# A change to a kernel

A Trainium2 kernel in raw Bass. Each change is traced through the code before it is run; then its result is given, and at the end why.

## The inputs

From the reference program:

~~~python
D_MODEL = 1024
BATCH = 1
SEQ = 256
DEPTH = 1
CHUNK = 64
RWKV_HEAD_DIM = 64
RWKV_WIDTH = D_MODEL
RWKV_HEADS = RWKV_WIDTH // RWKV_HEAD_DIM
CONV_WIDTH = D_MODEL
CONV_KERNEL = 31
DECAY_LORA = D_MODEL // 16
A_LORA = D_MODEL // 16
V_LORA = D_MODEL // 32
G_LORA = D_MODEL // 8
D_FF = -(-8 * D_MODEL // (3 * 256)) * 256
N_IN_COLS = 3 * RWKV_WIDTH + 2 * CONV_WIDTH + 2 * D_MODEL
RMS_EPS = 1e-6
LN_EPS = 1e-5
GN_EPS = 64e-5
DEPTH_2 = 2
N_MIXERS = 2
N_SSD = (DEPTH_2 + 1) // 2
N_FOX = DEPTH_2 // 2
EPS = 1e-6
SSD_EXPAND = 2
SSD_D_INNER = SSD_EXPAND * D_MODEL
SSD_HEAD_DIM = 64
SSD_HEADS = SSD_D_INNER // SSD_HEAD_DIM
SSD_GROUPS = 4
SSD_HPG = SSD_HEADS // SSD_GROUPS
SSD_STATE = 128
SSD_CONV = 4
SSD_CHUNK = 128
SSD_CONV_DIM = SSD_D_INNER + 2 * SSD_GROUPS * SSD_STATE
SSD_IN_DIM = SSD_D_INNER + SSD_CONV_DIM + SSD_HEADS
FOX_HEAD_DIM = 64
FOX_HEADS = D_MODEL // FOX_HEAD_DIM
FOX_D = FOX_HEADS * FOX_HEAD_DIM
FOX_IN_DIM = 4 * FOX_D + FOX_HEADS
def setup_inputs(seed=0):
    out = dict(first_inputs(seed))
    for name, value in second_inputs(seed + 1).items():
        if name != "x":
            out[name + "_2"] = value
    return out
def setup_inputs(seed=0):
    import zlib
    import numpy as np
    out = dict(_drawn_inputs(seed))
    spreads = {}
    factors = {'decay_w1': 4.08,
     'decay_w2': 4.126,
     'k_k': 2.744,
     'gn_b': 8.0,
     'conv_b': 4.208,
     'conv_ln_b': 8.0,
     'mix_norm_g_2': 6.533,
     'ffn_norm_g_2': 8.0,
     'ssd_conv_b_2': 7.052,
     'ssd_d_2': 145.309,
     'ssd_norm_g_2': 8.0,
     'fox_b_f_2': 12.407,
     'fox_q_norm_g_2': 88.845,
     'fox_k_norm_g_2': 34.262,
     'ffn_conv_b_2': 8.0,
     'final_norm_g_2': 22.673}
    for name, (base, spread) in spreads.items():
        noise = np.random.default_rng([zlib.crc32(name.encode()), seed]).standard_normal(out[name].shape)
        drawn = base * np.exp(spread * noise) if base else spread * noise
        out[name] = __import__('jax').numpy.asarray(drawn.astype(out[name].dtype))
    for name, factor in factors.items():
        out[name] = (out[name] * factor).astype(out[name].dtype)
    return out
~~~

## The kernel

This version passes the check below. Parts that the changes do not touch are left out, as marked.

~~~python
import itertools
from contextlib import ExitStack
import concourse.bass as bass
from concourse import mybir
F32 = mybir.dt.float32
F32R = mybir.dt.float32r
ALU = mybir.AluOpType
ACT = mybir.ActivationFunctionType
AX_X = mybir.AxisListType.X
P = 128
T = 256
D = 1024
KC = D // P
FF = 2816
FC = FF // P
UNIT_COLS = 512
M_PER_UNIT = UNIT_COLS // P
# ... lines 18 to 23 left out
CONV_TAPS, PE_PAIRS = 31, 2
SSD_INNER, SSD_HEADS, SSD_GROUPS, SSD_TAPS = 2048, 32, 4, 4
SSD_Z, SSD_XBC = SSD_INNER // P, (SSD_INNER + 2 * SSD_GROUPS * P) // P
# ... lines 27 to 30 left out
    def __init__(self, name, sources, nkc, k_split=1, dmas=(1, 1), by_k=False):
        self.name, self.sources, self.nkc, self.k_split, self.dmas, self.by_k = name, sources, nkc, k_split, dmas, by_k
# ... lines 33 to 51 left out
def build(nc, a, out):
    ctx = ExitStack()
    with ctx:
        sems = {}
        def sem(name):
            if name not in sems:
                sems[name] = ctx.enter_context(nc.semaphore(name))
            return sems[name]
        def sb(name, shape, dt=F32):
            return ctx.enter_context(nc.sbuf_tensor(name, shape, dt))
        raw = [sb(f"raw{i}", [P, KC, UNIT_COLS]) for i in range(2)]
        w_hi = [sb(f"w_hi{i}", [P, KC, P], F32R) for i in range(M_PER_UNIT)]
        w_lo = [sb(f"w_lo{i}", [P, KC, P], F32R) for i in range(M_PER_UNIT)]
        x_res = sb("x_res", [P, KC, T])
        x_hi_base = nc.sbuf_base
        x_hi = sb("x_hi", [P, KC, T], F32R)
        x_lo = sb("x_lo", [P, KC, T], F32R)
        sub_base = nc.sbuf_base
        sub = sb("sub", [P, 12, T])
        arena_base = nc.sbuf_base
        pj = sb("pj", [P, 96, T])
        ident = sb("ident", [P, P])
        ones = sb("ones", [P, P])
        blk = sb("blk", [P, P])
        tri = sb("tri", [P, P])
# ... lines 77 to 82 left out
        rstd = sb("rstd", [P, T])
# ... lines 84 to 86 left out
        heads_col = sb("heads_col", [SSD_HEADS, 4])
        fox_g = sb("fox_g", [P, 4])
        keep = sb("keep", [P, 4 * KC])
        d_skip = sb("d_skip", [P, SSD_Z])
        d_rows = sb("d_rows", [P, SSD_HEADS])
# ... lines 92 to 156 left out
        z_t, xbc, y_ssd = pj[:, 0:16, :], pj[:, 16:40, :], pj[:, 40:56, :]
        x_gain = pj[:, 40:48, :]
        xdt = pj[:, 56:72, :].rearrange("p a b -> p (a b)").rearrange("p (c f) -> p c f", c=2)
        x_hi_plain = nc.alloc_sbuf_tensor_at("x_hi_plain", [P, KC * T], F32, offset=x_hi_base)
        x_lo_plain = nc.alloc_sbuf_tensor_at("x_lo_plain", [P, KC * T], F32, offset=x_hi_base + KC * T * 4)
        xdt_end = x_lo_plain[:, :]
        NATT = 6
        att = [pj[:, t:t + 2, :].rearrange("p a b -> p (a b)").rearrange("p (h l) -> p h l", l=P) for t in (80, 82, 72, 74, 76, 78)]
        cbm = pj[:, 84:88, :].rearrange("p a b -> p (a b)").rearrange("p (c g l) -> p c g l", c=2, g=SSD_GROUPS)
        st_ssd = pj[:, 88:96, :].rearrange("p a b -> p (a b)")
        conv_in = [sub[:, i, :] for i in range(4)]
        dt_z, dt_e, dt, acs = (sub[0:SSD_HEADS, i, :] for i in (8, 9, 10, 11))
        tok_heads = sb("tok_heads", [P, 5, SSD_HEADS])
        da_end = small[:, 0:P]
# ... lines 171 to 177 stand in the diff
        yz_lo = nc.alloc_sbuf_tensor_at("yz_lo", [P, SSD_Z, T], F32R, offset=arena_base + 16 * T * 4)
        q_t, k_t, v_t, gate_t = (pj[:, 8 * i:8 * i + 8, :] for i in range(4))
        o_fox = v_t
        o_hi, o_lo = act_hi[:, 0:KC, :], act_hi[:, KC:2 * KC, :]
        fox_tmp = pj[:, 32:40, :]
# ... lines 183 to 203 left out
        pb = [ctx.enter_context(nc.psum_tensor(f"pb{i}", [P, 512], F32)) for i in range(8)]
# ... lines 205 to 209 left out
        acs_dram = nc.dram_tensor("acs_dram", [3, SSD_HEADS, P], F32, kind="Internal").ap()
        sub_in = nc.dram_tensor("sub_in", [P, RWKV_HEADS * T // 4], F32, kind="Internal").ap()
        bonus_dram = nc.dram_tensor("bonus_dram", [RWKV_HEADS, T], F32, kind="Internal").ap()
# ... lines 213 to 215 left out
        def cols(ap, first):
            v = ap.rearrange("(k p) n -> p k n", p=P)
            return lambda u: [(c, v[:, :, bass.ds(first + UNIT_COLS * u + c.start, HALF)]) for c in halves]
# ... lines 219 to 221 left out
        def k_split(ap, nkc, parts):
# ... lines 223 to 238 left out
        L = {}
        order = []
        def layer(name, sources, nkc, **kw):
            L[name] = Layer(name, sources, nkc, **kw)
            order.append(L[name])
# ... lines 244 to 249 left out
        layer("v", cols(w_in, 2 * D), [KC] * 2)
        layer("ug", cols(w_in, 3 * D), [KC] * 4)
        layer("z", cols(w_in, 5 * D), [KC] * 4)
        layer("conv_out", cols(a["w_conv_out"][0], 0), [KC] * 2)
        layer("rwkv_out", cols(a["w_rwkv_out"][0], 0), [KC] * 2)
        layer("w_out", cols(a["w_out"][0], 0), [KC] * 2)
# ... lines 256 to 262 stand in the diff
        layer("fox_qk", cols(a["fox_w_in_2"][0], 0), [KC] * 4)
        layer("fox_v", k_halves(a["fox_w_in_2"][0][:, 2 * D:3 * D], [KC], 1), [KC] * 2, by_k=True)
        layer("fox_g", cols(a["fox_w_in_2"][0], 3 * D), [KC] * 2)
        layer("fox_out", cols(a["fox_w_out_2"][0], 0), [KC] * 2)
        layer("up2", gate_up(up2[1][:, 0:FF], up2[1][:, FF:2 * FF]), [KC] * 11)
# ... lines 268 to 273 stand in the diff
            ly.landed, ly.free = ([], []), ([], [])
            for u in range(len(ly)):
                s = unit % 2
                for half in range(2):
# ... lines 278 to 284 stand in the diff
                item += M_PER_UNIT
                if u % ly.k_split == ly.k_split - 1:
                    evac += M_PER_UNIT
# ... lines 288 to 294 stand in the diff
                with eng.Fori(lead // 2, lead // 2 + pairs) as i:
                    for p in range(2):
                        body(2 * i + p, p, False)
            for u in range(lead + 2 * pairs if pairs else 0, n):
# ... lines 299 to 301 left out
        BANKS = M_PER_UNIT
# ... lines 303 to 307 left out
        def pe_layer(pe, ly, hi, lo, in_ready, in_base, hook=None, after_two=None, halfway=None, spread=None, before_last=None):
            def body(u, p, last):
# ... lines 310 to 317 left out
                        pe.wait_ge(sem("evac_done"), ly.evac0 + m + 1)
# ... lines 319 to 324 left out
                                pe.wait_ge(sem("w_lo_ready"), ly.item0 + m + 1)
# ... lines 326 to 331 left out
                if spread and isinstance(u, int) and u == 0:
# ... lines 333 to 339 left out
                        pe.wait_ge(sem("evac_done"), ly.evac0 + m + 1)
                        pe.wait_ge(sem("w_lo_ready"), ly.item0 + m + 1)
# ... lines 342 to 353 left out
                    for m in range(done):
                        if m == 2:
                            spread()
                        for k in (nk - 2, nk - 1):
                            mm = products(m, k)
# ... lines 359 to 364 stand in the diff
                        if before_last and isinstance(u, int) and (u, m, k) == (0, 0, nk - 1):
                            before_last()
                        if isinstance(u, int) and u < ly.k_split and m == 0:
                            pe.wait_ge(sem(in_ready), in_base + k0 + k + 1)
                        o = pb[m][:, 0:T]
                        pe.matmul(o, w_hi[m][:, k, :], hi[:, k0 + k, :], start=first and k == 0, stop=False)
# ... lines 371 to 391 left out
        def act_head(act, ly, u, p, m):
            s = (ly.u0 + p) % 2
            nk = ly.nkc[u] if isinstance(u, int) else KC
            if m % (M_PER_UNIT // 2) == 0:
                half = m // (M_PER_UNIT // 2)
                act.wait_ge(sem(f"landed{s}{half}"), nth(ly, u, p, ly.landed[half]))
            if ly.name == "lora_in" and m == 2:
                act.wait_ge(sem("lora_steps"), 5)
            act.wait_ge(sem("block_done"), ly.item0 + M_PER_UNIT * u + m + 1)
            act.activation(piece(ly, u, w_hi[m], nk, m), raw_piece(ly, u, s, nk, m), ACT.Copy).then_inc(sem("w_hi_ready"), 1)
# ... lines 402 to 407 stand in the diff
        SPREAD = ("up0", "ssd_z")
        BRANCH_ADDS, TREE_ADDS, TILE_ADDS = 4, 2, 6
# ... lines 410 to 428 left out
        def act_layer(act, ly, hook=None, lead=0, nxt=None, begin=None):
# ... lines 430 to 437 left out
        def dve_layer(dve, ly, out_block, hook=None, rest_last=False, nxt=None, begin=None, lead=0):
# ... lines 439 to 453 left out
        def par_col(name, i):
            c = col[name]
            return par[:, c + i:c + i + 1] if isinstance(i, int) else par[:, bass.ds(c + i, 1)]
# ... lines 457 to 461 left out
            def go(self, ins):
                ins.then_inc(self.sem, 1)
                self.n += 1
            def sync(self):
                self.eng.wait_ge(self.sem, self.n)
            def link(self, ins):
                self.go(ins)
                self.sync()
        X_BASE = {0: 0, 1: 4 * KC, 2: 5 * KC, 3: 6 * KC, 4: 7 * KC, "fox": 8 * KC, 5: 9 * KC}
# ... lines 471 to 496 left out
        def _(sp):
            sp.dma_start(x_tok, a["x"][0].rearrange("(c p) d -> p c d", p=P)).then_inc(sem("x_loaded"), 16)
            load_params(sp, range(1), "par_first", slice(0, PAR_SHARE))
            for ly in order:
                s0 = ly.u0 % 2
                def body(u, p, last):
                    s = (ly.u0 + p) % 2
                    nk = ly.nkc[u] if isinstance(u, int) else KC
                    for half in range(2):
                        parts = ly.sources(u)[half:half + 1] if ly.by_k else [x for x in ly.sources(u) if x[0].start // HALF == half]
                        if not parts:
                            continue
                        if not isinstance(u, int):
# ... lines 510 to 515 stand in the diff
                if ly.name == "down0":
                    sp.wait_ge(sem("w_lo_ready"), L["up0"].item1)
                    sp.dma_start(dt_w, a["ssd_w_in_2"][0].rearrange("(k p) n -> p k n", p=P)[:, :, 5120:5120 + SSD_HEADS]).then_inc(sem("dt_w_loaded"), 16)
                if ly.name == "down1":
                    sp.wait_ge(sem("w_lo_ready"), L["up1"].item1)
                    sp.dma_start(fox_w, a["fox_w_in_2"][0].rearrange("(k p) n -> p k n", p=P)[:, :, 4 * D:4 * D + FOX_HEADS]).then_inc(sem("small_loaded"), 16)
                if ly.name == "down2":
                    sp.dma_start(gain_last, a["final_norm_g_2"].rearrange("(a d) -> a d", a=1).broadcast_to([P, D])).then_inc(sem("small_loaded"), 16)
                if ly.name == "conv_out":
                    for i, name in enumerate(("ssd_dt_bias_2", "ssd_a_log_2")):
                        sp.dma_start(heads_col[:, i:i + 1], a[name][0].rearrange("(h a) -> h a", a=1)).then_inc(sem("small_loaded"), 16)
                    sp.dma_start(heads_col[0:FOX_HEADS, 2:3], a["fox_b_f_2"][0].rearrange("(h a) -> h a", a=1)).then_inc(sem("small_loaded"), 16)
                    for h in range(2):
                        for i, name in enumerate(("fox_q_norm_g_2", "fox_k_norm_g_2")):
                            sp.dma_start(fox_g[64 * h:64 * h + 64, i:i + 1], a[name][0].rearrange("(d a) -> d a", a=1)).then_inc(sem("small_loaded"), 16)
# ... lines 531 to 537 left out
                        sp.dma_start(w2[rows, D * i:D * i + D], a[n][0]).then_inc(sem("small_loaded"), 16)
                else:
                    units(sp, ly, body)
            for i in range(4):
                c, b = divmod(i, 2)
                half = slice(UNIT_COLS * b, UNIT_COLS * b + UNIT_COLS)
# ... lines 544 to 547 left out
        def _(pool):
# ... lines 549 to 580 left out
            def add(i, j):
# ... lines 582 to 603 left out
            for h in range(2):
                src = bonus_dram.rearrange("(a m h) t -> h a m t", a=1, h=2)[h]
# ... lines 606 to 614 left out
            def decay_piece(i):
                c, hq = divmod(i, 8)
                src = acs_dram[c].rearrange("(a h) l -> a (h l)", a=1)[:, 4 * P * hq:4 * P * hq + 4 * P]
# ... lines 618 to 624 left out
            pool.wait_ge(sem("abs_ready"), 1)
# ... lines 626 to 628 left out
            pool.wait_ge(sem("acs_ready"), 2)
            pool.dma_start(acs_dram[0:2].rearrange("c h l -> h c l"), acs.rearrange("h (c l) -> h c l", c=2)).then_inc(sem("sub_dma"), 16)
            pool.wait_ge(sem("sub_dma"), ACS_OUT)
            for i in range(NATT):
                decay_piece(i)
            pool.wait_ge(sem("da_ready"), 1)
            pool.dma_start(acs_dram[2], acs_exp).then_inc(sem("sub_dma"), 16)
            pool.wait_ge(sem("sub_dma"), ACS_OUT + 16)
# ... lines 637 to 643 stand in the diff
                if i - NATT + 2 < SSD_Z // 2:
                    skip_pair(i - NATT + 2)
# ... lines 646 to 650 left out
            pool.dma_start(key_bias[1].rearrange("p h k -> p (h k)"), flat.broadcast_to([P, FOX_HEADS * T])).then_inc(sem("sub_dma"), 16)
            pool.wait_ge(sem("sub_dma"), 176)
            for o, i in ((key_bias[0], key_bias[1][:, :, 0:P]), (key_bias[1][:, :, P:T], key_bias[1][:, :, P:T])):
                link(pool.affine_select(out=o, in_=i, compare_op=ALU.is_ge, fill=MASKED, base=0,
                                        pattern=[[0, FOX_HEADS], [-1, P]], channel_multiplier=1))
                pool.nop().then_inc(sem("key_bias_ready"), 1)
            silu_tiles(L["up2"], 2)
        @block.scalar
        def _(act):
# ... lines 660 to 689 left out
            def mix_keep(i, tiles):
                for k in tiles:
                    first = L["rk"].evac0 + KC * i if i < 2 else L["v"].evac0
                    act.wait_ge(sem("evac_done"), first + k + 1 + BANKS)
                    act.activation(slot((R, K, V)[i])[:, k, :], unmixed[i][:, k, :], ACT.Copy,
                                   scale=keep[:, KC * i + k:KC * i + k + 1]).then_inc(sem("mix_kept"), 1)
# ... lines 696 to 715 left out
            def lora_pair_evac(first):
                for j in (first, first + 1):
                    act.wait_ge(sem("lora2_done"), j + 1)
                    for f, dst, bias in ((0, W, "decay_w0"), (1, A, "a_0")):
                        bank = pb[4 + 2 * (j % 2) + f]
                        go(act.activation(slot(dst)[:, 2 * j, :], bank[:, 0:T], ACT.Sigmoid, bias=par_col(bias, 2 * j)))
                        act.activation(slot(dst)[:, 2 * j + 1, :], bank[:, T:2 * T], ACT.Sigmoid,
                                       bias=par_col(bias, 2 * j + 1)).then_inc(sem("lora_ready"), 1)
# ... lines 724 to 730 left out
            def v_stages(u, m):
# ... lines 732 to 742 left out
                if i == 3:
                    sync()
                    act.wait_ge(sem("lora_ready"), 8)
                    for k in range(KC):
                        act.activation(rate_tmp[:, k, :], slot(A)[:, k, :], ACT.Identity, scale=par_col("k_a", k),
                                       bias=keep[:, 3 * KC + k:3 * KC + k + 1]).then_inc(sem("mix_kept"), 1)
# ... lines 749 to 761 left out
            def tap_weights(q, first, last):
                for s in range(first, last):
                    for c in range(2):
# ... lines 765 to 767 left out
                        act.activation(diag[n % NDIAG], ident2[:, :], ACT.Copy,
                                       scale=par_col("conv_dw_pe", 2 * (CONV_TAPS * q + CONV_TAPS - 1 - s) + c)).then_inc(sem("tap_ready"), 1)
            def gate_half(h):
                act.wait_ge(sem("evac_done"), L["ug"].evac0 + BANKS + KC + 4 * h + 4)
# ... lines 772 to 851 left out
                    act.wait_ge(sem("evac_done"), L["z"].evac0 + BANKS + KC)
# ... lines 853 to 883 left out
            act.wait_ge(sem("evac_done"), L["z"].evac1 + BANKS)
# ... lines 885 to 917 left out
                    act.wait_ge(sem("evac_done"), first + k + 1 + BANKS)
# ... lines 919 to 933 left out
            def ffn(n, up, down, nxt=None, down_hook=None):
                src = g_tile if n == 0 else c_tile
                def sig(u, m):
                    if n == 0:
                        act.wait_ge(sem("evac_done"), up.evac0 + M_PER_UNIT * u + m + 1 + BANKS)
# ... lines 939 to 942 left out
                    act.wait_ge(sem("evac_done"), up.evac0 + M_PER_UNIT * u + m + 3 + BANKS)
# ... lines 944 to 984 left out
            def z_sigmoids(u):
                act.wait_ge(sem("evac_done"), L["ssd_z"].evac0 + M_PER_UNIT * (u + 1) + BANKS)
                q = slice(M_PER_UNIT * u, M_PER_UNIT * (u + 1))
                act.activation(z_t[:, q, :], z_t[:, q, :], ACT.Silu).then_inc(sem("z_silu"), 1)
            def z_hook(u, m):
                if m == 1 and u:
                    z_sigmoids(u - 1)
# ... lines 992 to 1023 stand in the diff
            def square(q):
                act.wait_ge(sem("y_out_ssd"), 8 + q + 1)
                if q >= 4:
                    act.wait_ge(sem("yz_sum"), q // 2 - 1)
                act.activation(sub[:, 2 * (q % 4):2 * (q % 4) + 2, :], y_ssd[:, 2 * q:2 * q + 2, :], ACT.Square).then_inc(sem("yz_sq"), 1)
            def roots(groups):
# ... lines 1030 to 1033 left out
                for g in groups:
                    act.activation(sub[:, 8 + g, :], sub[:, 8 + g, :], ACT.Exp, scale=-0.5).then_inc(sem("yz_root"), 1)
# ... lines 1036 to 1038 left out
                    act.activation(yz_hi[:, m, :], y_ssd[:, m, :], ACT.Copy).then_inc(sem("yz_hi_ready"), 1)
            def state_copy(g):
                act.wait_ge(sem("st_done"), g + 1)
# ... lines 1042 to 1054 stand in the diff
                if i in STATE_AFTER:
                    state_copy(STATE_AFTER.index(i))
                if i == 10:
                    act.wait_ge(sem("evac_done"), L["ssd_z"].evac1 + BANKS)
# ... lines 1059 to 1096 left out
                act.wait_ge(sem("evac_done"), blocks + BANKS)
# ... lines 1098 to 1105 left out
                    act.wait_ge(sem("abs_ready"), 2)
                    link(act.activation(dt_e[0:FOX_HEADS, :], dt_e[0:FOX_HEADS, :], ACT.Exp, scale=-1.0))
                    act.activation(dt_e[0:FOX_HEADS, :], dt_e[0:FOX_HEADS, :], ACT.Ln, bias=1.0).then_inc(sem("log_ready"), 1)
# ... lines 1109 to 1126 left out
                act.wait_ge(sem("evac_done"), L["fox_g"].evac0 + BANKS + O_GROUP * (g + 1))
# ... lines 1128 to 1173 left out
        def _(dve):
            ch = Chain(dve, "dve_chain")
            go, sync, link = ch.go, ch.sync, ch.link
            stt, tt, ts = dve.scalar_tensor_tensor, dve.tensor_tensor, dve.tensor_scalar
# ... lines 1178 to 1181 left out
                    ALU.mult, ALU.subtract).then_inc(sem("x_lo_ready"), 1)
# ... lines 1183 to 1192 left out
                    tt(o, pb[m][:, 0:T], rstd[:, :], ALU.mult).then_inc(sem("evac_done"), 1)
                return out_block
            for i in range(BANKS):
                dve.nop().then_inc(sem("evac_done"), 1)
# ... lines 1197 to 1239 left out
                dve.wait_ge(sem("evac_done"), L["lora_in"].evac0 + BANKS + 2 + i + 1)
# ... lines 1241 to 1359 left out
                    tt(o, z_bank(j), rstd[:, :], ALU.mult).then_inc(sem("evac_done"), 1)
# ... lines 1361 to 1401 left out
                    tt(lo[:, k, :], slot(src)[:, k, :], hi[:, k, :].bitcast(F32), ALU.subtract).then_inc(sem("x_lo_ready"), 1)
# ... lines 1403 to 1450 left out
                tt(o, o, pb[m][:, 0:T], ALU.mult).then_inc(sem("evac_done"), 1)
# ... lines 1452 to 1474 left out
                tt(z, z, pb[m][:, 0:T], ALU.mult).then_inc(sem("evac_done"), 1)
                dve.wait_ge(sem("evac_done"), L["rwkv_out"].evac0 + M_PER_UNIT * u + m + 1 + BANKS)
# ... lines 1477 to 1489 left out
                    dve.tensor_copy(tile(src, j), pb[m][:, 0:T]).then_inc(sem("evac_done"), 1)
                    if j == KC - 1:
                        dve.wait_ge(sem("evac_done"), L["down0" if i else "w_out"].evac1 + BANKS)
                        tt(sub[:, j, :], tile(src, j), tile(src, j), ALU.mult).then_inc(sem("osq_last"), 1)
                return out_block
            def post_norm(i, n, src, name, nxt):
# ... lines 1496 to 1498 left out
                def scale(k):
                    go(stt(tile(src, k), tile(src, k), par_col(name, k), rstd[:, :], ALU.mult, ALU.mult))
                def add(k):
# ... lines 1502 to 1528 left out
                        tt(g_tile[m], pb[m][:, 0:T], rstd[:, :], ALU.mult).then_inc(sem("evac_done"), 1)
# ... lines 1530 to 1533 left out
                        tt(a_tile[m - 2], pb[m][:, 0:T], s_tile[m - 2], ALU.mult).then_inc(sem("evac_done"), 1)
# ... lines 1535 to 1548 left out
                                dve.wait_ge(sem("evac_done"), up.evac0 + M_PER_UNIT * u + m + 1 + BANKS)
# ... lines 1550 to 1561 left out
                dve.nop().then_inc(sem("evac_done"), 1)
# ... lines 1563 to 1569 left out
            def gain_in(n):
                name, o = NORMS[n]
                for k in range(KC):
                    ts(x_gain[:, k, :], x_res[:, k, :], par_col(name, o + k), None, ALU.mult).then_inc(sem("gain_ready"), 1)
            def z_gain(u, m):
                if (u, m) == (1, 0):
                    gain_in(2)
# ... lines 1577 to 1584 stand in the diff
                dve.wait_ge(sem("xbc_conv"), M_PER_UNIT * u + m + 1)
                tt(conv_in[m], pb[m][:, 0:T], rstd[:, :], ALU.mult).then_inc(sem("evac_done"), 1)
                if m >= 2:
                    xbc_taps(u, 2 * (m - 2))
            def xbc_taps(u, first):
# ... lines 1590 to 1624 stand in the diff
                tt(xdt[:, c, 512 * b:512 * b + 512].rearrange("p (h d) -> p h d", d=HEAD),
                   pb[i % 2][:, :].rearrange("p (h d) -> p h d", d=HEAD),
                   tok_heads[:, 2 + c, 8 * b:8 * b + 8].unsqueeze(2).broadcast_to([P, 8, HEAD]), ALU.mult).then_inc(sem("xdt_ready"), 1)
                if c == 0:
                    dve.wait_ge(sem("xdt_ready"), b + 1)
                    tt(xdt_end[:, 512 * b:512 * b + 512].rearrange("p (h d) -> p h d", d=HEAD),
# ... lines 1631 to 1642 stand in the diff
                for m in range(4 * g, 4 * g + 4):
                    stt(y_ssd[:, m, :], y_ssd[:, m, :], par_col("ssd_norm_g_2", m), sub[:, 8 + g, :], ALU.mult, ALU.mult).then_inc(sem("yn_ready"), 1)
# ... lines 1645 to 1655 left out
            for i in range(17):
# ... lines 1657 to 1662 left out
                if i < 16:
                    c, hq = divmod(i, 8)
# ... lines 1665 to 1667 left out
                if i >= 1:
                    c, hq = divmod(i - 1, 8)
# ... lines 1670 to 1672 left out
                    src = pb[2 + (i - 1) % 2][:, 0:T].rearrange("p (m l) -> p m l", l=P)
# ... lines 1674 to 1726 left out
                    dve.wait_ge(sem("narrow_done"), 2)
# ... lines 1728 to 1732 left out
                    stt(dt_e[0:nh, :], dt_z[0:nh, :], -1.0, dt_z[0:nh, :], ALU.mult, ALU.max).then_inc(sem("abs_ready"), 1)
                if (u, m) == (2, 3):
                    dve.wait_ge(sem("log_ready"), 2)
# ... lines 1736 to 1752 left out
                       ALU.mult).then_inc(sem("evac_done"), M_PER_UNIT // 2)
            def o_rest(k):
                dve.wait_ge(sem("x_hi_ready"), X_BASE["fox"] + k + 1)
                tt(o_lo[:, k, :], o_fox[:, k, :], o_hi[:, k, :].bitcast(F32), ALU.subtract).then_inc(sem("x_lo_ready"), 1)
# ... lines 1757 to 1790 left out
                    tt(gate_t[:, j, :], pb[5][:, 0:T], rstd[:, :], ALU.mult).then_inc(sem("evac_done"), 1)
# ... lines 1792 to 1825 left out
                        dve.wait_ge(sem("small_loaded"), 16 * 14)
# ... lines 1827 to 1843 left out
        def _(pe):
# ... lines 1845 to 1862 left out
            def turn(o, i):
                n = i.shape[0]
                return pe.transpose(o, i, ident[0:n, 0:n])
# ... lines 1866 to 1911 left out
                    pe.wait_ge(sem("small_loaded"), 16 * 3)
# ... lines 1913 to 1948 left out
                    pe.wait_ge(sem("w_lo_ready"), ly.item0 + j + 1)
                    if j >= 2:
                        pe.wait_ge(sem("evac_done"), ly.evac0 + BANKS + j - 1)
# ... lines 1952 to 1957 left out
                pe.wait_ge(sem("evac_done"), L["z"].evac0 + BANKS + min(last, len(L["z"]) * M_PER_UNIT))
# ... lines 1959 to 1985 left out
            pe.wait_ge(sem("evac_done"), L["ug"].evac1 + BANKS)
# ... lines 1987 to 2083 left out
            def post_squares(i):
# ... lines 2085 to 2090 left out
                mm(pb[7][:, 0:T], ones[:, :], sub[:, KC - 1, :], start=False, stop=True).then_inc(sem("osum_done"), 1)
# ... lines 2092 to 2095 left out
            def narrow_product(w, n, nth):
                pe.wait_ge(sem("gain_ready"), KC * nth)
                for k in range(KC):
                    ins = mm(pb[4][0:n, 0:T], w[:, k, 0:n], x_gain[:, k, :], start=k == 0, stop=k == KC - 1)
                ins.then_inc(sem("narrow_done"), 1)
# ... lines 2101 to 2111 stand in the diff
                    pe.wait_ge(sem("xdt_ready"), i - 1)
                for r in range(4):
                    ins = turn(pb[i % 2][:, P * r:P * r + P], xbc[:, 4 * b + r, P * c:P * c + P])
                ins.then_inc(sem("xs_turned"), 1)
            pe.wait_ge(sem("evac_done"), L["ssd_xbc"].evac1 + BANKS)
# ... lines 2117 to 2131 stand in the diff
                    ins = mm(pb[4 + g][:, 0:T], ones[:, :], sub[:, 4 * (g % 2) + m, :], start=m == 0, stop=m == 3)
                ins.then_inc(sem("yz_sum"), 1)
            def chunk_state(g):
                pe.wait_ge(sem("b_tok_ready"), 1)
                pe.wait_ge(sem("xdt_end_ready"), g + 1)
                pe.wait_ge(sem("cbm_ready"), 2)
                if g >= 2:
                    pe.wait_ge(sem("st_ready"), g - 1)
                mm(pb[6 + g % 2][:, :], b_tok[:, g, :], xdt_end[:, 512 * g:512 * g + 512], start=True, stop=True).then_inc(sem("st_done"), 1)
            def state_product(b):
                pe.wait_ge(sem("heads_ready"), 1)
# ... lines 2143 to 2148 left out
            for i in range(17):
                if i >= 1:
                    j = i - 1
                    c, hq = divmod(j, 8)
# ... lines 2153 to 2155 left out
                    if c == 1:
                        pe.wait_ge(sem("eab_used"), hq // 2 + 1)
                        for i2 in range(2):
                            mm(pb[2 + j % 2][:, P * i2:P * i2 + P], ident[:, :], y_ssd[:, 2 * hq + i2, P:T], start=i2 == 0, stop=False, skip_group_check=True)
                        pe.wait_ge(sem("skip_made"), hq + 1)
                        for i2 in range(2):
                            m = 2 * hq + i2
                            mm(pb[2 + j % 2][:, P * i2:P * i2 + P], skip_diag[m], xbc[:, m, P:T], start=False, stop=False, skip_group_check=True)
                    for r in range(4):
                        h = 4 * hq + r
# ... lines 2166 to 2171 stand in the diff
                    chunk_state(i // 2)
                if i in (3, 5, 7, 9):
# ... lines 2174 to 2184 left out
                    pe.wait_ge(sem("small_loaded"), 16 * 13)
# ... lines 2186 to 2191 left out
                    pe.wait_ge(sem("abs_ready"), 2)
# ... lines 2193 to 2197 left out
                pe.wait_ge(sem("evac_done"), ly.evac0 + BANKS - (2 if u == 0 else 0))
                for m in range(M_PER_UNIT):
                    pe.wait_ge(sem("w_lo_ready"), ly.item0 + M_PER_UNIT * u + m + 1)
# ... lines 2201 to 2219 left out
            pe.wait_ge(sem("evac_done"), L["fox_v"].evac0 + BANKS + M_PER_UNIT)
# ... lines 2221 to 2233 left out
                    pe.wait_ge(sem("evac_done"), L["fox_v"].evac1 + BANKS)
                if i % 2 == 0 and i < FOX_UNITS:
                    j = i // 2
                    pe.wait_ge(sem("w_lo_ready"), gates.item0 + j + 1)
                    pe.wait_ge(sem("evac_done"), gates.evac0 + BANKS + j)
# ... lines 2239 to 2288 left out
                    pe.wait_ge(sem("w_lo_ready"), ly.item0 + M_PER_UNIT * u + m + 1)
# ... lines 2290 to 2323 left out
~~~

## The check

Each version is built for the chip and then run in the instruction-level simulator with its race detector on. The run must end, and the outputs must be finite and agree with the reference within bounds. A version can fail by a data race, a semaphore race, a deadlock, NaN or inf, wrong values, a read of memory that it has not written, or a refusal by the build. The simulator fills memory that was never written with NaN and refuses most reads of bytes that still belong to an earlier tile.

## Change 1, to the kernel above

~~~diff
--- before.py
+++ after.py
@@ -171,7 +171,7 @@
         eab = y_ssd[:, :, P:T]
         dt_w = pj[:, 90, :].rearrange("p (k n) -> p k n", n=SSD_HEADS)
         acs_exp = small[:, P:T]
-        b_tok = x_hi_plain[:, 0:512].rearrange("p (g n) -> p g n", g=SSD_GROUPS)
+        b_tok = sub[:, 4:6, :].rearrange("p a b -> p (a b)").rearrange("p (g n) -> p g n", g=SSD_GROUPS)
         skip_diag = [t[:, P * i:P * i + P] for t in (scan_mask, rs) for i in range(2)]
         skip_diag += [x_hi_plain[:, 512 + P * i:512 + P * i + P] for i in range(SSD_Z - 4)]
         yz_hi = nc.alloc_sbuf_tensor_at("yz_hi", [P, SSD_Z, T], F32R, offset=arena_base + 56 * T * 4)
@@ -256,7 +256,9 @@
         layer("up0", gate_up(a["ffn_w_gate"][0], a["ffn_w_up"][0]), [KC] * 11)
         layer("down0", k_split(a["ffn_w_down"][0], down_kc, 3), down_kc * 2, k_split=3)
         layer("ssd_z", cols(a["ssd_w_in_2"][0], 0), [KC] * 4)
-        layer("ssd_xbc", cols(a["ssd_w_in_2"][0], SSD_INNER), [KC] * 6)
+        XBC_ORDER, XBC_POOL = (4, 5, 0, 1, 2, 3), 3
+        xbc_cols = cols(a["ssd_w_in_2"][0], SSD_INNER)
+        layer("ssd_xbc", lambda u: xbc_cols(XBC_ORDER[u]), [KC] * 6)
         layer("ssd_out", k_split(a["ssd_w_out_2"][0], [8, 8], 2), [8, 8] * 2, k_split=2)
         layer("up1", gate_up(up2[0][:, 0:FF], up2[0][:, FF:2 * FF]), [KC] * 11)
         layer("down1", k_split(down2[0], down_kc, 3), down_kc * 2, k_split=3)
@@ -268,6 +270,8 @@
         layer("down2", k_halves(down2[1], down_kc, 3), down_kc * 2, k_split=3, by_k=True)
         landed = [[0, 0], [0, 0]]
         unit, item, evac = 0, 0, 0
+        POOL_LOW = {}
+        POOL_LOW["ssd_xbc"] = lambda u, last: u - XBC_POOL + 1 if last == M_PER_UNIT else 0
         occupant, kept_by_k = [[None, None], [None, None]], [False, False]
         for ly in order:
             ly.u0, ly.item0, ly.evac0 = unit, item, evac
@@ -278,7 +282,8 @@
                     landed[s][half] += 16 * ly.dmas[half]
                     ly.landed[half].append(landed[s][half])
                     ly.free[half].append(occupant[s][1 if ly.by_k != kept_by_k[s] else half])
-                    occupant[s][half] = ("w_lo_ready", item + M_PER_UNIT // 2 * (half + 1))
+                    last = M_PER_UNIT // 2 * (half + 1)
+                    occupant[s][half] = ("w_lo_ready", item + last, ly.name, POOL_LOW[ly.name](u, last) if ly.name in POOL_LOW else 0)
                     if half:
                         kept_by_k[s] = ly.by_k
                 unit += 1
@@ -288,7 +293,7 @@
             ly.item1, ly.evac1 = item, evac
         def units(eng, ly, body, lead=0):
             n = len(ly)
-            pairs = (n - lead - 2) // 2 if n >= 6 and ly.k_split == 1 else 0
+            pairs = (n - lead - 2) // 2 if n >= 6 and ly.k_split == 1 and ly.name != "ssd_xbc" else 0
             for u in range(lead if pairs else 0):
                 body(u, u % 2, False)
             if pairs:
@@ -359,6 +364,8 @@
                         mm.then_inc(sem("block_done"), 1)
                 for m in range(done, M_PER_UNIT):
                     pe.wait_ge(sem("w_lo_ready"), ly.item0 + M_PER_UNIT * u + m + 1)
+                    if ly.name == "ssd_xbc" and u >= XBC_POOL and m == M_PER_UNIT - 1:
+                        pe.wait_ge(sem("low_ssd_xbc"), u - XBC_POOL + 1)
                     if first:
                         pe.wait_ge(sem("evac_done"), ly.evac0 + M_PER_UNIT * group + m + 1)
                     for k in range(nk):
@@ -402,6 +409,10 @@
         def dve_rest(dve, ly, u, p, m):
             s = (ly.u0 + p) % 2
             nk = ly.nkc[u] if isinstance(u, int) else KC
+            if ly.name == "ssd_xbc" and u >= XBC_POOL and m == M_PER_UNIT - 1:
+                dve.wait_ge(sem("w_lo_ready"), ly.item0 + M_PER_UNIT * u + m)
+                dve.nop().then_inc(sem("w_lo_ready"), 1)
+                return
             dve.wait_ge(sem("w_hi_ready"), ly.item0 + M_PER_UNIT * u + m + 1)
             dve.tensor_tensor(piece(ly, u, w_lo[m], nk, m), raw_piece(ly, u, s, nk, m), piece(ly, u, w_hi[m], nk, m).bitcast(F32),
                               ALU.subtract).then_inc(sem("w_lo_ready"), 1)
@@ -510,6 +521,8 @@
                             sp.wait_ge(sem("w_lo_ready"), ly.item0 + M_PER_UNIT * (u - 2) + M_PER_UNIT // 2 * (half + 1))
                         elif ly.free[half][u]:
                             sp.wait_ge(sem(ly.free[half][u][0]), ly.free[half][u][1])
+                            if ly.free[half][u][3] > 0:
+                                sp.wait_ge(sem(f"low_{ly.free[half][u][2]}"), ly.free[half][u][3])
                         for c, src in parts:
                             dst = raw[s][:, c, :] if ly.by_k else raw[s][:, 0:nk, c]
                             sp.dma_start(dst, src).then_inc(sem(f"landed{s}{half}"), 16)
@@ -637,7 +650,12 @@
             for h in range(2):
                 src = acs_dram[2].rearrange("(a m t) l -> t a m l", a=1, t=2)[h]
                 pool.dma_start(eab[64 * h:64 * h + 64, :, :], src.broadcast_to([64, SSD_Z, P])).then_inc(sem("sub_dma"), 16)
-            pool.wait_ge(sem("evac_done"), L["ssd_xbc"].evac1 + BANKS)
+            ly, m = L["ssd_xbc"], M_PER_UNIT - 1
+            for u in range(XBC_POOL, len(ly)):
+                pool.wait_ge(sem("w_hi_ready"), ly.item0 + M_PER_UNIT * u + m + 1)
+                pool.tensor_tensor(w_lo[m][:, :, :], raw[(ly.u0 + u) % 2][:, :, P * m:P * m + P], w_hi[m][:, :, :].bitcast(F32),
+                                   ALU.subtract).then_inc(sem("low_ssd_xbc"), 1)
+            pool.wait_ge(sem("evac_done"), ly.evac1 + BANKS)
             for i in range(NATT, 16):
                 pool.wait_ge(sem("y_done"), i - NATT + 1)
                 decay_piece(i)
@@ -992,32 +1010,42 @@
             act_layer(act, L["ssd_z"], z_hook, begin=lambda: norm_root(2), nxt=L["ssd_xbc"])
             z_sigmoids(len(L["ssd_z"]) - 1)
             def xbc_hook(u, m):
-                def tile_of(j):
-                    return xbc[:, j, :] if isinstance(j, int) else pj[:, bass.ds(SSD_Z + j, 1), :].rearrange("p a b -> p (a b)")
-                j = M_PER_UNIT * u + m
+                j, t = M_PER_UNIT * u + m, M_PER_UNIT * XBC_ORDER[u] + m
                 act.wait_ge(sem("evac_done"), L["ssd_xbc"].evac0 + j + 1 + BANKS)
-                act.activation(tile_of(j), conv_in[m], ACT.Identity, scale=par_col("ssd_conv_w_2", (SSD_TAPS - 1) * SSD_XBC + j),
-                               bias=par_col("ssd_conv_b_2", j)).then_inc(sem("xbc_begun"), 1)
-                if m == 1 and (not isinstance(u, int) or u):
+                act.activation(xbc[:, t, :], conv_in[m], ACT.Identity, scale=par_col("ssd_conv_w_2", (SSD_TAPS - 1) * SSD_XBC + t),
+                               bias=par_col("ssd_conv_b_2", t)).then_inc(sem("xbc_begun"), 1)
+                if m == 1 and u:
                     xbc_sigmoids(u - 1)
-                if isinstance(u, int) and (u, m) == (0, 1):
-                    step_sizes()
-            def step_sizes():
+                if (u, m) == (0, 1):
+                    step_logs()
+                if (u, m) == (0, 3):
+                    step_decays()
+                if u >= 4 and m % 2 == 0:
+                    differences(2 * (u - 4) + m // 2)
+            def step_logs():
                 log_exp()
                 act.wait_ge(sem("small_loaded"), 16 * 12)
                 go(act.activation(heads_col[:, 3:4], heads_col[:, 1:2], ACT.Exp))
                 act.wait_ge(sem("abs_ready"), 1)
                 link(act.activation(dt_e, dt_e, ACT.Exp, scale=-1.0))
                 act.activation(dt_e, dt_e, ACT.Ln, bias=1.0).then_inc(sem("log_ready"), 1)
+            def step_decays():
                 act.wait_ge(sem("acs_ready"), 2)
                 act.activation(acs_exp, acs[:, P:T], ACT.Exp)
                 act.activation(da_end, acs[:, 0:P], ACT.Exp, scale=-1.0, bias=acs[:, P - 1:P]).then_inc(sem("da_ready"), 1)
             def xbc_sigmoids(u):
                 for i in range(M_PER_UNIT):
-                    j = M_PER_UNIT * u + i
-                    act.wait_ge(sem("xbc_conv"), M_PER_UNIT + j + 1)
-                    t = xbc[:, j, :] if isinstance(u, int) else pj[:, bass.ds(M_PER_UNIT * (u + SSD_Z // M_PER_UNIT) + i, 1), :].rearrange("p a b -> p (a b)")
+                    act.wait_ge(sem("xbc_conv"), M_PER_UNIT + M_PER_UNIT * u + i + 1)
+                    t = xbc[:, M_PER_UNIT * XBC_ORDER[u] + i, :]
                     act.activation(t, t, ACT.Silu).then_inc(sem("xbc_ready"), 1)
+            def differences(i):
+                c, hq = divmod(i, 8)
+                act.wait_ge(sem(f"decay_landed{i % 2}"), 16 * (i // 2 + 1))
+                if i == 0:
+                    act.wait_ge(sem("heads_ready"), 1)
+                for r in range(4):
+                    t, h = att[i % NATT][:, r, :], 4 * hq + r
+                    go(act.activation(t, t, ACT.Relu, scale=-1.0, bias=tok_heads[:, c, h:h + 1]))
             act_layer(act, L["ssd_xbc"], xbc_hook, lead=2, nxt=L["ssd_out"])
             xbc_sigmoids(len(L["ssd_xbc"]) - 1)
             log_exp()
@@ -1042,13 +1070,8 @@
                 act.activation(st_ssd[:, 512 * g:512 * g + 512], pb[6 + g % 2][:, :], ACT.Copy).then_inc(sem("st_ready"), 1)
             STATE_AFTER = (3, 6, 8, 11)
             for i in range(16):
-                c, hq = divmod(i, 8)
-                act.wait_ge(sem(f"decay_landed{i % 2}"), 16 * (i // 2 + 1))
-                if i == 0:
-                    act.wait_ge(sem("heads_ready"), 1)
-                for r in range(4):
-                    t, h = att[i % NATT][:, r, :], 4 * hq + r
-                    go(act.activation(t, t, ACT.Relu, scale=-1.0, bias=tok_heads[:, c, h:h + 1]))
+                if i >= 4:
+                    differences(i)
                 sync()
                 t = att[i % NATT].rearrange("p h l -> p (h l)")
                 act.activation(t, t, ACT.Exp, scale=-1.0).then_inc(sem("att_exp"), 1)
@@ -1577,8 +1600,6 @@
             dve_layer(dve, L["ssd_z"], scaled(lambda j: z_t[:, j, :]), z_gain, begin=lambda: norm_scale(2), nxt=L["ssd_xbc"])
             ly = L["ssd_xbc"]
             n_xbc = SSD_XBC
-            def xbc_tile(j):
-                return xbc[:, j, :] if isinstance(j, int) else pj[:, bass.ds(SSD_Z + j, 1), :].rearrange("p a b -> p (a b)")
             for m in range(M_PER_UNIT):
                 dve.nop().then_inc(sem("xbc_conv"), 1)
             def xbc_block(u, m):
@@ -1590,35 +1611,43 @@
                 for s in range(1, SSD_TAPS):
                     for i in range(2):
                         m = first + i
-                        j = M_PER_UNIT * u + m
-                        t = xbc_tile(j)
+                        j, x = M_PER_UNIT * u + m, M_PER_UNIT * XBC_ORDER[u] + m
+                        t = xbc[:, x, :]
                         if s == 1:
                             dve.wait_ge(sem("xbc_begun"), j + 1)
                         else:
                             dve.wait_ge(sem("xbc_step"), 8 * u + 2 * first + 2 * (s - 2) + i + 1)
-                        stt(t[:, s:T], conv_in[m][:, 0:T - s], par_col("ssd_conv_w_2", (SSD_TAPS - 1 - s) * n_xbc + j), t[:, s:T],
+                        stt(t[:, s:T], conv_in[m][:, 0:T - s], par_col("ssd_conv_w_2", (SSD_TAPS - 1 - s) * n_xbc + x), t[:, s:T],
                             ALU.mult, ALU.add).then_inc(sem("xbc_conv" if s == SSD_TAPS - 1 else "xbc_step"), 1)
             def step_sizes(u, m):
-                if not (isinstance(u, int) and (u, m) == (0, 1)):
-                    return
-                dve.wait_ge(sem("narrow_done"), 1)
-                dve.wait_ge(sem("small_loaded"), 16 * 12)
-                for h in range(2):
-                    go(dve.tensor_copy(d_skip[64 * h:64 * h + 64, :], d_rows[64 * h:64 * h + 64, h::2]))
-                link(tt(dt_z, pb[4][0:SSD_HEADS, 0:T], rstd[0:SSD_HEADS, :], ALU.mult))
-                link(ts(dt_z, dt_z, heads_col[:, 0:1], None, ALU.add))
-                stt(dt_e, dt_z, -1.0, dt_z, ALU.mult, ALU.max).then_inc(sem("abs_ready"), 1)
-                dve.wait_ge(sem("log_ready"), 1)
-                link(stt(dt, dt_z, 0.0, dt_e, ALU.max, ALU.add))
-                link(ts(dt_z, dt, heads_col[:, 3:4], -1.0, ALU.mult, ALU.mult))
-                for c in range(2):
-                    s = slice(c * P, c * P + P)
-                    dve.tensor_tensor_scan(acs[:, s], ones[0:SSD_HEADS, :], dt_z[:, s], 0.0, ALU.mult, ALU.add).then_inc(sem("acs_ready"), 1)
+                if (u, m) == (0, 1):
+                    dve.wait_ge(sem("narrow_done"), 1)
+                    dve.wait_ge(sem("small_loaded"), 16 * 12)
+                    for h in range(2):
+                        go(dve.tensor_copy(d_skip[64 * h:64 * h + 64, :], d_rows[64 * h:64 * h + 64, h::2]))
+                    link(tt(dt_z, pb[4][0:SSD_HEADS, 0:T], rstd[0:SSD_HEADS, :], ALU.mult))
+                    link(ts(dt_z, dt_z, heads_col[:, 0:1], None, ALU.add))
+                    stt(dt_e, dt_z, -1.0, dt_z, ALU.mult, ALU.max).then_inc(sem("abs_ready"), 1)
+                if (u, m) == (0, 3):
+                    dve.wait_ge(sem("log_ready"), 1)
+                    link(stt(dt, dt_z, 0.0, dt_e, ALU.max, ALU.add))
+                    link(ts(dt_z, dt, heads_col[:, 3:4], -1.0, ALU.mult, ALU.mult))
+                    for c in range(2):
+                        s = slice(c * P, c * P + P)
+                        dve.tensor_tensor_scan(acs[:, s], ones[0:SSD_HEADS, :], dt_z[:, s], 0.0, ALU.mult, ALU.add).then_inc(sem("acs_ready"), 1)
+                if (u, m) == (3, 1):
+                    dve.wait_ge(sem("heads_turned"), 1)
+                    link(dve.tensor_copy(tok_heads[:, :, :].rearrange("p a h -> p (a h)"), pb[4][:, 0:5 * SSD_HEADS]))
+                    dve.nop().then_inc(sem("heads_ready"), 1)
+                if (u, m) in ((4, 1), (4, 3)):
+                    c = m // 2
+                    dve.wait_ge(sem("cb_done"), c + 1)
+                    tt(cbm[:, c], pb[6 + c][:, :].rearrange("p (g l) -> p g l", l=P),
+                       tri[:, :].unsqueeze(1).broadcast_to([P, SSD_GROUPS, P]), ALU.mult).then_inc(sem("cbm_ready"), 1)
+                if (u, m) == (5, 0):
+                    dve.wait_ge(sem("b_turned"), 1)
+                    dve.tensor_copy(b_tok.rearrange("p g n -> p (g n)"), pb[5][:, :]).then_inc(sem("b_tok_ready"), 1)
             dve_layer(dve, ly, xbc_block, step_sizes, rest_last=True, lead=2)
-            dve.wait_ge(sem("heads_turned"), 1)
-            flat_heads = tok_heads[:, :, :].rearrange("p a h -> p (a h)")
-            link(dve.tensor_copy(flat_heads, pb[4][:, 0:5 * SSD_HEADS]))
-            dve.nop().then_inc(sem("heads_ready"), 1)
             def heads_x(c, b):
                 i = 4 * c + b
                 dve.wait_ge(sem("xs_turned"), i + 1)
@@ -1631,12 +1660,6 @@
                        xdt[:, 0, 512 * b:512 * b + 512].rearrange("p (h d) -> p h d", d=HEAD),
                        tok_heads[:, 4, 8 * b:8 * b + 8].unsqueeze(2).broadcast_to([P, 8, HEAD]), ALU.mult).then_inc(sem("xdt_end_ready"), 1)
             heads_x(0, 0)
-            for c in range(2):
-                dve.wait_ge(sem("cb_done"), c + 1)
-                tt(cbm[:, c], pb[6 + c][:, :].rearrange("p (g l) -> p g l", l=P),
-                   tri[:, :].unsqueeze(1).broadcast_to([P, SSD_GROUPS, P]), ALU.mult).then_inc(sem("cbm_ready"), 1)
-            dve.wait_ge(sem("b_turned"), 1)
-            dve.tensor_copy(b_tok.rearrange("p g n -> p (g n)"), pb[5][:, :]).then_inc(sem("b_tok_ready"), 1)
             dve.wait_ge(sem("cbm_ready"), 2)
             def yz_norm(g):
                 dve.wait_ge(sem("yz_root"), g + 1)
@@ -2101,11 +2124,24 @@
             pe_layer(pe, L["ssd_z"], x_hi, x_lo, "x_lo_ready", X_BASE[2], spread=lambda: norm_sums(2))
             pe.wait_ge(sem("dt_w_loaded"), 16)
             narrow_product(dt_w, SSD_HEADS, 1)
-            pe_layer(pe, L["ssd_xbc"], x_hi, x_lo, "x_lo_ready", X_BASE[2])
-            pe.wait_ge(sem("da_ready"), 1)
-            for i, src in enumerate((acs[:, 0:P], acs[:, P:T], dt[:, 0:P], dt[:, P:T], da_end)):
-                ins = turn(pb[4][:, SSD_HEADS * i:SSD_HEADS * i + SSD_HEADS], src)
-            ins.then_inc(sem("heads_turned"), 1)
+            def early_products(u, m):
+                if (u, m) == (3, 0):
+                    pe.wait_ge(sem("da_ready"), 1)
+                    for i, src in enumerate((acs[:, 0:P], acs[:, P:T], dt[:, 0:P], dt[:, P:T], da_end)):
+                        ins = turn(pb[4][:, SSD_HEADS * i:SSD_HEADS * i + SSD_HEADS], src)
+                    ins.then_inc(sem("heads_turned"), 1)
+                if (u, m) in ((4, 0), (4, 2)):
+                    c = m // 2
+                    t = slice(P * c, P * c + P)
+                    pe.wait_ge(sem("xbc_ready"), 8)
+                    for g in range(SSD_GROUPS):
+                        ins = mm(pb[6 + c][:, P * g:P * g + P], xbc[:, 16 + g, t], xbc[:, 20 + g, t], start=True, stop=True)
+                    ins.then_inc(sem("cb_done"), 1)
+                if (u, m) == (4, 3):
+                    for g in range(SSD_GROUPS):
+                        ins = turn(pb[5][:, P * g:P * g + P], xbc[:, 16 + g, 0:P])
+                    ins.then_inc(sem("b_turned"), 1)
+            pe_layer(pe, L["ssd_xbc"], x_hi, x_lo, "x_lo_ready", X_BASE[2], early_products)
             def turn_x(c, b):
                 i = 4 * c + b
                 if i >= 2:
@@ -2117,15 +2153,6 @@
             pe.wait_ge(sem("xbc_ready"), 16)
             turn_x(0, 0)
             turn_x(0, 1)
-            pe.wait_ge(sem("xbc_ready"), SSD_XBC)
-            for c in range(2):
-                t = slice(P * c, P * c + P)
-                for g in range(SSD_GROUPS):
-                    ins = mm(pb[6 + c][:, P * g:P * g + P], xbc[:, 16 + g, t], xbc[:, 20 + g, t], start=True, stop=True)
-                ins.then_inc(sem("cb_done"), 1)
-            for g in range(SSD_GROUPS):
-                ins = turn(pb[5][:, P * g:P * g + P], xbc[:, 16 + g, 0:P])
-            ins.then_inc(sem("b_turned"), 1)
             def group_squares(g):
                 pe.wait_ge(sem("yz_sq"), 2 * (g + 1))
                 for m in range(4):
@@ -2166,6 +2193,8 @@
                         ins = mm(pb[2 + j % 2][64 * (h % 2):64 * (h % 2) + 64, P * (r // 2):P * (r // 2) + P],
                                  xdt[:, c, 64 * h:64 * h + 64], att[j % NATT][:, r, :], start=c == 0, stop=True, skip_group_check=c == 1)
                     ins.then_inc(sem("y_done"), 1)
+                if i == 0:
+                    pe.wait_ge(sem("xbc_ready"), SSD_XBC)
                 if i % 2 == 0 and 2 <= i // 2 + 2 < 8:
                     turn_x(*divmod(i // 2 + 2, 4))
                 if i in (1, 3, 5, 7):
~~~

### Trace

1. Hunks in order.
- `b_tok` moves from `x_hi_plain[:, 0:512]` to `sub[:, 4:6, :]`, 512 floats either way.
- `ssd_xbc` loads column units in the order 4, 5, 0, 1, 2, 3.
- `POOL_LOW` and a longer `occupant` tuple carry a second count.
- `units` unrolls `ssd_xbc`.
- PE waits `low_ssd_xbc` at m = 3 for u = 3, 4, 5.
- DVE gives that low part up and issues a nop on `w_lo_ready`.
- SP waits the low count before reusing a raw slot.
- Pool makes `w_lo[3]` for u = 3, 4, 5.
- ACT uses `t` for tiles, splits the step sizes over (0, 1) and (0, 3), and runs `differences` 0 to 3 early.
- DVE does the same split and takes the head, `cbm` and `b_tok` copies into the layer.
- PE issues their products in `early_products` on pb[4] to pb[7], and waits `xbc_ready` 24 inside the loop.

2. Does the order stay consistent over load, convolution and use? Trip u = 0 loads columns 2048 + 512·4, so m = 0 is tile 16. ACT writes `xbc[:, t, :]` with t = 4·4 + 0 = 16, using weight column 3·24 + 16 and bias 16. DVE's taps use x = 16 for the tile and its weights. Trip u = 2 gives t = 0 to 3; trip u = 5 gives t = 12 to 15. Counters `xbc_begun`, `xbc_conv` and `evac_done` keep j = 4u + m, the issue position. `xbc_sigmoids` waits 4 + 4u + i + 1 by position and touches 4·XBC_ORDER[u] + i. Both numberings agree.

3. Are these Python integers everywhere? `XBC_ORDER[u]` and `u >= XBC_POOL` need them. With `ly.name != "ssd_xbc"`, `pairs` is 0, so the lead loop is empty and the final range starts at 0 and covers 0 to 5. ACT's `go` inside the hook therefore counts real instructions. A prefetch of this layer from `ssd_z` passes u = 0, below 3.

4. Pool's low parts, trip u = 3. Reads: raw slot (u0 + 3) % 2 columns 384 to 511, and `w_hi[3]`. Pool waits `w_hi_ready` at item0 + 16. ACT increments that after `act.wait_ge(sem(f"landed...` and `block_done`, so the raw bytes have landed. `block_done` also puts PE's read of the old `w_lo[3]` from u = 2 behind it. The write is followed by `.then_inc(sem("low_ssd_xbc"), 1)`.

5. Who reads or overwrites next? PE waits `low_ssd_xbc` 1 before block m = 3 of u = 3, so `block_done` for it implies Pool is finished with `w_hi[3]`. ACT's rewrite of `w_hi[3]` at u = 4 waits that. Trip u = 5 wants count 3, and the first unit of `ssd_out` rewrites `w_lo[3]` only after ACT's head of it, hence after PE. The GPSIMD warning that consecutive Pool instructions are no barrier does not bite: each trip passes through PE and ACT, and one instruction writes no bytes that another reads.

6. Raw slot reuse. Half 1 of u = 3 records last = 4, so `POOL_LOW` gives 1; u = 4 gives 2 and u = 5 gives 3; half 0 gives 0. For u = 2 the value is 0 and for u = 0 it is -2, and `> 0` skips both. Unit 5's load into the slot of unit 3 waits `w_lo_ready` and low 1. `ssd_out` units 0 and 1 wait low 2 and 3. The early nop can thus not free a slot under Pool.

7. Can the nop bring `w_lo_ready` to a value ahead of an unfinished subtraction? DVE first does `dve.wait_ge(sem("w_lo_ready"), ly.item0 + M_PER_UNIT * u + m)`. At u = 3 that is item0 + 15, so item m = 2 has completed. The count remains a single ordered stream.

8. Operand legality on Pool: all three operands are SBUF, [128, 8, 128], no PSUM, 4-byte elements. The bitcast form is the one DVE uses. The Trainium skill does not say anything against a float32r output there; this is a small remaining doubt.

9. Does Pool reach its new loop in time? Before it come `acs_ready` 2 and `da_ready`, both from the step sizes at u = 0, then DMAs. `decay_piece`'s body and lines 626 to 628 are left out. The six first pieces fill six `att` slots, and nothing printed makes them wait for work after unit 3. Pool's `evac_done` wait follows the low loop, so it cannot hold PE.

10. Step sizes. DVE at (0, 1) waits `narrow_done`, then increments `abs_ready`. ACT at (0, 1) increments `xbc_begun` before `step_logs`, so DVE's taps at m = 2 can run. ACT at (0, 3) increments `xbc_begun` 4 before waiting `acs_ready` 2; DVE's (0, 3) taps use that, then its step scans after `log_ready`, which ACT issued at (0, 1). No cycle appears. The body of `dve_layer` is unseen; the earlier code made the same cross wait within one hook at (0, 1).

11. Early products. At (3, 0) PE waits `da_ready`, which is after DVE's read of pb[4] at (0, 1), then fills 160 columns. DVE copies at (3, 1) after `heads_turned`. At (4, 0) PE waits `xbc_ready` 8: positions 0 to 7 are tiles 16 to 23, exactly B and C, silued by ACT at (1, 1) and (2, 1). Those need only units up to 2 from PE. DVE's (4, 1) and (4, 3) wait `cb_done` 1 and 2 from PE's (4, 0) and (4, 2); (5, 0) waits `b_turned` from (4, 3). The layer itself uses pb[0] to pb[3], so banks are disjoint, and each copy out waits for its product.

12. `b_tok` in sub rows 4 and 5. `conv_in` holds rows 0 to 3 and the dt rows are 8 to 11. ACT's `square(2)` writes rows 4 and 5, after `y_out_ssd` 11, which belongs to the second chunk's products; PE issues `chunk_state(3)` at i = 7, earlier in its order, and matmuls complete in program order. The move is needed, since x_hi is still read at u = 5.

13. The removed `xbc_ready` 24. Before the loop PE waits 16: tiles 16 to 23 and 0 to 7. `turn_x(0, 0)` and `turn_x(0, 1)` read 0 to 7. `turn_x(0, 2)` at i = 0 reads 8 to 11, behind the new wait of 24; ACT reaches 24 right after its layer.

14. `differences` 0 to 3 at (4, 0), (4, 2), (5, 0), (5, 2) touch `att` slots 0 to 3. `heads_ready` comes from DVE (3, 1). The loop's `sync()` waits all `go` counts before Exp, and i from 4 takes the old path, with slot reuse behind `y_done`. The increments inside `decay_piece` are unseen but unchanged.

15. Weighing: no fault is found. The riskiest access is Pool's read of raw and `w_hi[3]` beside SP's reload, closed by `sp.wait_ge(sem(f"low_{ly.free[half][u][2]}"), ly.free[half][u][3])` and PE's low wait. Remaining doubt is a hook order in unseen layer bodies. The forecast is a pass.

Verdict before the run: it passes the check (chance of passing: 82 in 100).

### Result

The version passed the check. It also gave the right result on a Trainium2 chip.

## Why change 1 passed

A near version failed with a semaphore race:

~~~text
SemaphoreRace: PE (I-13095) waits for semaphore $107 w_lo_ready >= 183, which can be met by DVE (I-5055) (incremented it to 183) and also by DVE (I-5059) (incremented it to 184): on hardware the wait may pass after either.
~~~

From that version to this one:

~~~diff
--- before.py
+++ after.py
@@ -411,4 +411,5 @@
             nk = ly.nkc[u] if isinstance(u, int) else KC
             if ly.name == "ssd_xbc" and u >= XBC_POOL and m == M_PER_UNIT - 1:
+                dve.wait_ge(sem("w_lo_ready"), ly.item0 + M_PER_UNIT * u + m)
                 dve.nop().then_inc(sem("w_lo_ready"), 1)
                 return
~~~

The weakest place is the DVE `nop` that stands in for the low part handed to Pool. In each of units 3 to 5, DVE's subtraction for m = 2 raises `w_lo_ready` to `item0 + 4u + 3` on completion, and the `nop` adds the next one.

The PSUM page states the rule: a nop is a sequencer instruction, and its increment can fire while an earlier engine instruction is still in flight. The page shows this with a matmul. Here the nop's increment could overtake the subtraction's and itself bring the count to 183, and PE could then read an unfinished `w_lo[2]`.

The near version lacks exactly `dve.wait_ge(sem("w_lo_ready"), ly.item0 + M_PER_UNIT * u + m)`. Its message has PE waiting for 183, which I-5055 or I-5059 could meet. `item0` is a multiple of four, so 183 is an m = 2 value and 184 an m = 3 value. Likely I-5055 is the subtraction and I-5059 the nop; the message gives ids only. The wait holds the nop until m = 2 has completed, which leaves one possible incrementer per value.

Pool's own data is guarded separately by `low_ssd_xbc`, which PE awaits before block m = 3 and SP before reloading the raw slot. What the near version does on a chip is not run.

The trace in hindsight. Step 7 decided it: it names the wait and its count, `item0 + 15` at u = 3, which recounts as 12 + 3. It does not say why a nop may overtake, but it closes the race that the near version shows. The final weighing ranks Pool's read of raw and `w_hi[3]` as riskiest instead; SP's low wait guards the raw slot and PE's low wait guards `w_hi[3]`.



Step 4 leans on the unprinted start value of `block_done`, step 9 on left-out Pool lines, step 10 on the unseen `dve_layer` body, step 14 on the rest of `decay_piece`. The pass settles step 8's doubt about Pool's float32r output and step 15's about hook order, for this build, and the right result on the chip agrees.

To carry over. When work moves to another engine and a nop is left to keep the old semaphore's count, check that the nop waits for the engine instruction before it to complete, or is ordered after the wait that counts that instruction's increment, because its increment can otherwise arrive first.
